# A change to a kernel

A Trainium2 kernel in Tile for eight cores. Each change is traced through the code before it is run; then its result is given, and at the end why.

## The inputs

From the reference program:

~~~python
D_MODEL = 1024
BATCH = 1
SEQ = 256
DEPTH = 2
GRID_W = 64
CTX_LEN = 256
N_BRANCH = 4
WA = 256
CONF_K = 31
NA_HEADS = 4
NA_HEAD_DIM = 64
WB = NA_HEADS * NA_HEAD_DIM
NA_WIN_ROWS = 8
NA_WIN_COLS = 16
ATTN_SCALE = NA_HEAD_DIM ** -0.5
WC = 256
SC_K = 3
WD = 256
HY_ORDER = 2
HY_SHORT_K = 3
HY_PE_BANDS = 16
HY_PE_DIM = 1 + 2 * HY_PE_BANDS
HY_FILT_HID = 64
HY_FAST_DECAY = 0.3
HY_SLOW_DECAY = 1.5
HY_DECAY_TARGET = 1e-2
D_FF = 2816
N_MOD = 9
LN_EPS = 1e-5
ALPHA = (2 * DEPTH) ** 0.25
BETA = (8 * DEPTH) ** -0.25
OFF_A = 0
OFF_Q = OFF_A + 2 * WA
OFF_K = OFF_Q + WB
OFF_V = OFF_K + WB
OFF_SB = OFF_V + WB
OFF_SC = OFF_SB + WC
OFF_SX = OFF_SC + WC
OFF_HV = OFF_SX + WC
OFF_G = OFF_HV + (1 + HY_ORDER) * WD
P_IN = OFF_G + N_BRANCH * D_MODEL
kernel_name = 'hybrid_conv_na_hyena_diffusion_block'
~~~

The reference program's inputs, by name, type and shape, before any split over the cores:

~~~text
x: bfloat16 [1, 256, 1024]
c: bfloat16 [1, 1024]
ctx: bfloat16 [1, 256, 1024]
c_ctx: bfloat16 [1024]
w_mod: bfloat16 [2, 1024, 9216]
b_mod: bfloat16 [2, 9216]
post_ln_g: bfloat16 [2, 3, 1024]
post_ln_b: bfloat16 [2, 3, 1024]
ffn_w_in: bfloat16 [2, 2, 1024, 5632]
ffn_w_out: bfloat16 [2, 2, 2816, 1024]
w_in: bfloat16 [2, 1024, 6912]
b_in: bfloat16 [2, 6912]
conf_dw_w: bfloat16 [2, 31, 256]
conf_dw_b: bfloat16 [2, 256]
conf_ln_g: bfloat16 [2, 256]
conf_ln_b: bfloat16 [2, 256]
conf_w_proj: bfloat16 [2, 256, 1024]
na_rpb: bfloat16 [2, 4, 15, 31]
na_w_proj: bfloat16 [2, 256, 1024]
sc_conv_w: bfloat16 [2, 3, 256]
sc_w_proj: bfloat16 [2, 256, 1024]
hy_sconv_w: bfloat16 [2, 3, 768]
hy_sconv_b: bfloat16 [2, 768]
hy_w1: bfloat16 [2, 33, 64]
hy_b1: bfloat16 [2, 64]
hy_w2: bfloat16 [2, 64, 64]
hy_b2: bfloat16 [2, 64]
hy_freq: bfloat16 [2, 2, 64]
hy_w3: bfloat16 [2, 64, 1024]
hy_bias: bfloat16 [2, 2, 256]
hy_w_proj: bfloat16 [2, 256, 1024]
w_out: bfloat16 [2, 1024, 1024]
b_out: bfloat16 [2, 1024]
~~~

## The kernel

This version passes the check below. Parts that the changes do not touch are left out, as marked.

~~~python
import math
import ml_dtypes
import numpy as np
import concourse.bass as bass
from concourse import mybir
from concourse.dve_ops import TENSOR_ADD_SAT
BF = mybir.dt.bfloat16
F32 = mybir.dt.float32
I32 = mybir.dt.int32
ALU = mybir.AluOpType
ACTF = mybir.ActivationFunctionType
AX = mybir.AxisListType
G = [list(range(8))]
ALL = ("core_a", "core_b", "hbm")
D = 1024
# ... lines 16 to 38 left out
def _consts():
# ... lines 40 to 42 left out
    P = np.cos(ang)
    Q = -np.sin(ang)
    alt = (-1.0) ** t
    Qn = Q.copy()
    Qn[:, 0] = alt
    fc = np.concatenate([P, Qn], 1).reshape(2, 128, 4, 128).transpose(1, 0, 2, 3)
    Px = P[:, :128].copy()
    Px[:, 0] = alt
    Qx = Q[:, :128].copy()
# ... lines 52 to 55 left out
    icp = (w[:, None] * P.T) / 512
    icq = (2 * Q.T) / 512
# ... lines 58 to 91 left out
def kernel(tc, ins, outs):
    nc = tc.nc
    C = {k: nc.inline_tensor(v, name="cst_" + k) for k, v in _consts().items()}
# ... lines 95 to 97 left out
    V, A, T, P = nc.vector, nc.scalar, nc.tensor, nc.gpsimd
    flow = {"n": 0, "q": [], "after": None}
    def depend(inst, on):
        tc.add_manual_dep(inst.ins, on.ins.name, mybir.DependencyInfo(mybir.DependencyClass.Sync, mybir.DependencyReason.DATA), reason="pacing")
# ... lines 102 to 114 left out
    with es:
        wp = es.enter_context(tc.sbuf_pool(name="wp", bufs=1))
        kp = es.enter_context(tc.sbuf_pool(name="kp", bufs=1))
        wk = es.enter_context(tc.sbuf_pool(name="wk", bufs=1))
        pm = es.enter_context(tc.psum_pool(name="pm", bufs=5))
        pq = es.enter_context(tc.psum_pool(name="pq", bufs=3))
        def mm_tile(name):
            return pm.tile([128, 512], F32, name=name, tag="mm")
        def sm_tile(name):
            return pq.tile([128, 512], F32, name=name, tag="sm")
        def dbg(name, ap, shape, dt):
            if DBG is not None:
                d = nc.dram_tensor("dbg_" + name, shape, dt)
                dma(out=d[tuple(slice(None) for _ in shape)], in_=ap)
                DBG[name] = d
        xrow = kp.tile([64, D], BF, name="xrow")
        dma(out=xrow[0:32, :], in_=ins["x"][0, :, :])
        dma(out=xrow[32:64, :], in_=ins["ctx"][0, :, :])
        cst = kp.tile([16, 128], BF, name="cst")
        dma(out=cst[0:8, :], in_=ins["c"][0, :].rearrange("(k p) -> k p", p=128))
        dma(out=cst[8:16, :], in_=ins["c_ctx"][:].rearrange("(k p) -> k p", p=128))
        ident = kp.tile([128, 128], BF, name="ident")
        dma(out=ident[:], in_=C["ident"][:, :])
        epsr = kp.tile([2, 128], BF, name="epsr")
        A.dma_start(out=epsr[:], in_=C["eps"][:, :])
        wma, wmb, SA, SB = {}, {}, {}, {}
        win, wo2, wA, wD, wC, wv, wg, wcf = {}, {}, {}, {}, {}, {}, {}, {}
# ... lines 142 to 158 left out
        def load_params(l, part=2):
            b_in = ins["b_in"]
            pdma, pp = (P.dma_start, pid_p) if l == 0 else (dma, pid)
            if part != 1:
# ... lines 163 to 174 left out
            if part == 0:
# ... lines 176 to 194 left out
        def load_ffn(l, i):
            t = wp.tile([128, 8, 2, HID], BF, name=f"win{l}{i}", tag="win", bufs=2)
# ... lines 197 to 201 left out
        def load_wo2(l, i):
            o = wp.tile([128, 3, D], BF, name=f"wo2{l}{i}", tag="wo2", bufs=2)
# ... lines 204 to 207 left out
        def load_mix(l):
# ... lines 209 to 226 left out
            wg[l] = wp.tile([128, 8, 4, 128], BF, name=f"wg{l}", tag="wg")
# ... lines 228 to 236 left out
            wout[l] = wp.tile([128, D], BF, name=f"wout{l}", tag="wout")
# ... lines 238 to 250 left out
        P.memset(onesf[:], 1.0)
        onerow = kp.tile([1, 128], BF, name="onerow")
        P.memset(onerow[:], 1.0)
# ... lines 254 to 256 left out
        def load_filt(l):
            pdma, pp = (P.dma_start, pid_p) if l == 0 else (dma, pid)
            if l == 0:
                pdma(out=zt[:], in_=C["z"][:, :])
                pdma(out=dec[:].rearrange("p a b c -> p (a b c)"),
                    in_=C["dec"][:, :, :, :, :].rearrange("p r a b c -> p r (a b c)")[:, bass.ds(pp, 1), :].rearrange("p r f -> p (r f)"))
# ... lines 263 to 285 left out
        def alltoall(dst, src, stream, pat):
            with tc.collective(replica_groups=G, shared_outs=[dst], sems=1, stream=stream) as cc:
                (r,) = cc.sems
                inc = cc.remote_dma_broadcast_einops(dst, src, remote_sem=r, rearrange=pat)
                cc.wait_inc(r, inc, acquire=[dst])
            return cc.last_trigger
        PA, PB = {}, {}
        PM = {}
        def prep_bmod(l):
            PM[l] = kp.tile([128, 16], F32, name=f"PM{l}")
            ps = pq.tile([128, 1024], BF, name="psp", tag="sm")
            T.transpose(ps[:, 0:16], SM[l][:], ident[0:16, 0:16])
            V.tensor_copy(out=PM[l][:], in_=ps[:, 0:16])
        def prep_pa(l):
            PA[l] = kp.tile([128, 128], F32, name=f"PA{l}")
            ps = pq.tile([128, 1024], BF, name="psp", tag="sm")
            T.transpose(ps[:, 0:128], SA[l][:], ident[:])
            V.tensor_copy(out=PA[l][:], in_=ps[:, 0:128])
        def prep_pb(l):
            PB[l] = kp.tile([128, 32], F32, name=f"PB{l}")
            ps = pq.tile([128, 1024], BF, name="psp", tag="sm")
            T.transpose(ps[:, 128:160], SB[l][:], ident[0:32, 0:32])
            V.tensor_copy(out=PB[l][:], in_=ps[:, 128:160])
        xf = {}
        ps = pq.tile([128, 1024], BF, name="psx", tag="sm")
        for k in range(8):
            T.transpose(ps[:, 64 * k : 64 * k + 64], xrow[:, 128 * k : 128 * k + 128], ident[0:64, 0:64])
        T.transpose(ps[:, 512:528], cst[:], ident[0:16, 0:16])
        for s in range(2):
            xf[s] = wk.tile([128, 8, 32], F32, name=f"x0{s}", tag=f"xn{s}")
# ... lines 316 to 323 left out
        mods, trig = {}, {}
        def mod_part(l, which):
            wt, nt, c0 = (wma[l], 2, 0) if which == 0 else (wmb[l], 7, 2)
            ps = sm_tile("psmod")
            for t in range(nt):
                for k in range(8):
                    T.matmul(ps[:, 2 * t : 2 * t + 2], lhsT=wt[:, k, 128 * t : 128 * t + 128], rhs=sv[:, k, :], start=(k == 0), stop=(k == 7))
            own = kp.tile([128, nt, 2], F32, name=f"mown{l}{which}")
            V.tensor_tensor(out=own[:], in0=ps[:, 0 : 2 * nt].rearrange("p (t s) -> p t s", s=2),
                            in1=PM[l][:, c0 : c0 + nt].unsqueeze(2).to_broadcast([128, nt, 2]), op=ALU.add)
            full = kp.tile([128, 8, nt * 2], F32, name=f"mall{l}{which}")
            trig["mod", l, which] = gather(full[:], own[:].rearrange("p t s -> p (t s)"), "m", "R p f -> S p R f")
            return full
        derived = {}
        def prep_mod_a(l):
            mods[l, 0] = mod_part(l, 0)
            derive_a(l)
        def derive_a(l):
            m = mods[l, 0][:].rearrange("p r (j s) -> p (r j) s", s=2)
            sc = kp.tile([128, 8, 2], F32, name=f"sc0{l}")
            V.tensor_scalar(out=sc[:], in0=m[:, 8:16, :], scalar1=1.0, scalar2=None, op0=ALU.add)
            for s in range(2):
                derived[l, "sh0", s] = m[:, 0:8, s]
                derived[l, "sc0", s] = sc[:, :, s]
        def prep_mod_b(l):
            mods[l, 1] = mod_part(l, 1)
            derive_b(l)
        def derive_b(l):
            m = mods[l, 1][:].rearrange("p r (j s) -> p (r j) s", s=2)
            q = kp.tile([128, 6, 8, 2], F32, name=f"scb{l}")
            for i, (mi, mul, add) in enumerate([(2, 0.25, 0.0), (4, 1.0, 1.0), (5, 0.5, 0.0), (7, 1.0, 1.0), (8, 0.25, 0.0)]):
                V.tensor_scalar(out=q[:, i], in0=m[:, (mi - 2) * 8 : (mi - 2) * 8 + 8, :], scalar1=mul, scalar2=add, op0=ALU.mult, op1=ALU.add)
            V.tensor_tensor(out=q[:, 5], in0=m[:, 24:32, :], in1=PA[l][:, 48:56].unsqueeze(2).to_broadcast([128, 8, 2]), op=ALU.mult)
            for s in range(2):
                derived[l, "g2", s] = q[:, 0, :, s]
                derived[l, "sc1", s] = q[:, 1, :, s]
                derived[l, "sh1", s] = m[:, 8:16, s]
                derived[l, "g5", s] = q[:, 2, :, s]
                derived[l, "sc2", s] = q[:, 3, :, s]
                derived[l, "sh2", s] = m[:, 32:40, s]
                derived[l, "g8", s] = q[:, 4, :, s]
                derived[l, "bo5", s] = q[:, 5, :, s]
# ... lines 366 to 407 left out
        def modulate_gather(s, xn, sc, sh, dst):
            m, r = stats(xn, ones1, 8, s)
            h = wk.tile([128, 8, 32], BF, name="h", tag=f"h{s}")
            li = affine(h[:], xn, m, r, sc, sh, s)
            tg = gather(dst, h[:].rearrange("p k t -> p (k t)"), f"s{s}", "R p f -> S p R f")
            return tg
        def residual(s, xn, bo=None):
            xs = wk.tile([128, 8, 32], F32, name="xs", tag=f"xs{s}")
            if bo is None:
                A.activation(out=xs[:], in_=xn, func=ACTF.Copy, scale=ALPHA)
            else:
# ... lines 419 to 427 stand in the diff
            y = wk.tile([128, 8, 32], F32, name="y", tag=f"y{s}")
            V.tensor_tensor(out=y[:], in0=ps[:, 0:256].rearrange("p (k t) -> p k t", k=8), in1=xs[s][:], op=ALU.add)
            yield
            m, r = stats(y[:], ones1, 8, s)
            x = wk.tile([128, 8, 32], F32, name="xn", tag=f"xn{s}")
            affine(x[:], y[:], m, r, PA[l][:, 8 * i : 8 * i + 8], PA[l][:, 24 + 8 * i : 32 + 8 * i], s)
            xn[s] = x
            yield
            if nxt is not None:
                l2, key, dst, bo = nxt
                modulate_gather(s, x[:], derived[l2, "sc" + key, s], derived[l2, "sh" + key, s], dst())
                xs[s] = residual(s, x[:], derived[l2, "bo5", s] if bo else None)
                yield
        def ffn_tile(s):
            return wk.tile([128, 8, 8, 32], BF, name="hF", tag=f"hF{s}", bufs=1)
        last = {}
        def out_proj(s, kts, gate, pool=None):
            prt = wk.tile([128, 8, 8, 32], BF, name="part", tag=f"part{s}", bufs=1)
            for m2 in range(4):
# ... lines 447 to 450 left out
                        T.matmul(po[:, 256 * mi : 256 * mi + 256], lhsT=lh[:, 128 * m : 128 * m + 128], rhs=rh, start=(j == 0), stop=(j == len(kts) - 1))
                for mi in range(2):
                    m = 2 * m2 + mi
                    src = po[:, 256 * mi : 256 * mi + 256].rearrange("p (r t) -> p r t", r=8)
                    if mi == 0:
                        last["a"] = A.activation(out=prt[:, :, m, :], in_=src, func=ACTF.Copy, scale=gate[:, m : m + 1])
# ... lines 457 to 466 stand in the diff
                V.tensor_copy(out=g[:], in_=derived[l, key, s])
                gates_c[l, key, s] = g
            return gates_c[l, key, s]
        def ffn_hid(s, l, i):
            hT = hF[s]
            hid = wk.tile([128, 3, 256], BF, name="hid", tag=f"hid{s}")
            hids[s] = hid
            for j, (o, m) in enumerate(KT):
# ... lines 475 to 479 left out
                th = wk.tile([128, 256], F32, name="th", tag="th", bufs=2)
                ia = A.activation(out=th[0:m], in_=pg[0:m, 256:512], func=ACTF.Tanh, scale=0.5)
                V.scalar_tensor_tensor(out=th[0:m], in0=th[0:m], scalar=1.0, in1=pg[0:m, 256:512], op0=ALU.add, op1=ALU.mult)
                iv = V.tensor_tensor(out=hid[0:m, j], in0=th[0:m], in1=pg[0:m, 0:256], op=ALU.mult)
                fill(ia, iv, 7)
                yield
        def ffn_out(s, l, i, key):
            hid = hids[s]
            yield from out_proj(s, [(wo2[l, i][0:m, j], hid[0:m, j]) for j, (o, m) in enumerate(KT)], gate_cols(l, key, s))
        def ffn(s, l, i, key):
            yield from ffn_hid(s, l, i)
            yield from ffn_out(s, l, i, key)
        def run(order, **gens):
            for c in order:
                if c in gens:
                    next(gens[c], None)
        def drain(*gens):
            for g in gens:
                for _ in g:
                    pass
        KPP, KQQ, dg3, dgc, Bt = {}, {}, {}, {}, {}
        def rr_sin(out, arg, tmp):
            V.tensor_scalar(out=tmp, in0=arg, scalar1=1.0 / (2 * math.pi), scalar2=12582912.0, op0=ALU.mult, op1=ALU.add)
            V.tensor_scalar(out=tmp, in0=tmp, scalar1=-12582912.0, scalar2=None, op0=ALU.add)
            V.scalar_tensor_tensor(out=arg, in0=tmp, scalar=-2 * math.pi, in1=arg, op0=ALU.mult, op1=ALU.add)
# ... lines 505 to 511 stand in the diff
                yield
            yield from filt_k(l, wf, h)
        def filt_w(l):
            wf = kp.tile([64, 3, 128], F32, name=f"wf{l}")
            V.tensor_copy(out=wf[0:33, 0, 0:64], in_=w1b[l][0:33, 0, :])
            V.tensor_copy(out=wf[:, 1, 0:64], in_=w1b[l][:, 1, :])
            V.tensor_copy(out=wf[:, 2, :], in_=w3b[l][:].rearrange("k q c -> k (q c)"))
            return wf
        def filt_h(l, i, wf, hp):
            h = wk.tile([64, 256], F32, name="fh", tag=f"fh{i}", bufs=1)
            tmp = wk.tile([64, 256], F32, name="ft", tag="fh2", bufs=1)
            ps = sm_tile("psh")
            if i == 0:
                T.matmul(ps[0:64, 0:256], lhsT=wf[0:33, 0, 0:64], rhs=zt[:], start=True, stop=True)
            else:
                T.matmul(ps[0:64, 0:256], lhsT=wf[:, 1, 0:64], rhs=hp[:], start=True, stop=True)
            ar = wk.tile([64, 256], F32, name="fa", tag="fh3", bufs=1)
# ... lines 529 to 531 left out
        def filt_k(l, wf, h):
            hk = wk.tile([128, 2, 2, 64], F32, name="hk", tag="fh2", bufs=1)
            for tt in range(2):
                ps = sm_tile("psk")
                T.matmul(ps[:, 0:128], lhsT=h[:, 128 * tt : 128 * tt + 128], rhs=wf[:, 2, :], start=True, stop=True)
# ... lines 537 to 539 left out
            yield
            sq = wk.tile([128, 2, 128], F32, name="fsq", tag="fh3", bufs=1)
# ... lines 542 to 545 left out
            yield
            nr = wk.tile([128, 128], F32, name="nr", tag="nr", bufs=1)
# ... lines 548 to 551 left out
            sd = wk.tile([128, 2, 2, 64], BF, name="sd", tag="sd", bufs=1)
            tm = wk.tile([128, 64], F32, name="ftm", tag="ftm", bufs=1)
# ... lines 554 to 566 left out
            yield
# ... lines 568 to 577 left out
        def d3_(l):
            d3 = kp.tile([128, 3, 128], BF, name=f"d3{l}")
            dg3[l] = d3
            for j in range(3):
                V.tensor_scalar(out=d3[:, j], in0=ident[:], scalar1=PB[l][:, 17 + j : 18 + j], scalar2=None, op0=ALU.mult)
        def diags(l):
            dc = kp.tile([128, 31, 2, 128], BF, name="dc", tag="dc")
            dgc[l] = dc
            for j in range(31):
                c = 56 + 2 * j
                fa.append((dc[:, j, 0], PA[l][:, c : c + 1]))
                fp.append((dc[:, j, 1], PA[l][:, c + 1 : c + 2]))
        fa, fp = [], []
        def fill_a(n):
            for _ in range(min(n, len(fa))):
                o, c = fa.pop(0)
                A.activation(out=o, in_=ident[:], func=ACTF.Copy, scale=c)
        def fill_p(n):
            for _ in range(min(n, len(fp))):
                o, c = fp.pop(0)
                P.tensor_tensor(out=o, in0=ident[:], in1=c.to_broadcast([128, 128]), op=ALU.mult)
        def fill(ia, iv, n):
            if fa:
                with tc.issue_after(ia.ins), tc.issue_after(iv.ins):
                    fill_a(n)
                    fill_p(n)
        def attn_bias(l):
            b = kp.tile([128, 4, 64], BF, name=f"bt{l}")
            Bt[l] = b
            half = pv % 2
            for ql in range(2):
                sl = slice(64 * ql, 64 * ql + 64)
                V.tensor_tensor(out=b[sl], in0=rp[l][sl, bass.ds(3 - ql - 2 * half, 4), :],
                                in1=msk[sl, 0, :].unsqueeze(1).to_broadcast([64, 4, 64]), op=ALU.mult)
            V.tensor_tensor(out=b[:], in0=b[:], in1=msk[:, 1, :].unsqueeze(1).to_broadcast([128, 4, 64]), op=ALU.add)
        hM = {}
        for s in range(2):
            hM[s] = kp.tile([128, 10, 8, 32], BF, name=f"hM{s}")
            P.memset(hM[s][:, 0], 0.0)
            P.memset(hM[s][:, 9], 0.0)
        c3 = {}
        for s in range(2):
            c3[s] = kp.tile([128, 258], BF, name=f"c3{s}")
            P.memset(c3[s][:], 0.0)
# ... lines 622 to 631 left out
        def kv(s, l):
            pk = mm_tile("pk")
            psC, psD = pk[:, 0:256], pk[:, 256:512]
            proj(psC, wC[l], s)
            proj(psD, wD[l], s)
            kT[s] = wk.tile([64, 256], BF, name="kT", tag=f"kT{s}")
            V.tensor_scalar(out=kT[s][:], in0=psC[64:128], scalar1=PB[l][64:128, 15:16], scalar2=None, op0=ALU.add)
            vD = wk.tile([128, 256], BF, name="vD", tag="vD")
            A.activation(out=vD[:], in_=psD, func=ACTF.Copy)
            transp_v(s, vD)
            yield
        def mixer(s, l):
            br = wk.tile([128, 256], BF, name="br", tag=f"br{s}", bufs=1)
            P.memset(br[64:128, 128:256], 0.0)
            half = pv % 2
            nk = 512 if s == 0 else 256
            hw = wk.tile([128, 8, 96], BF, name="hw", tag="Phw")
            V.tensor_copy(out=hw[:].rearrange("p k (r t) -> p r k t", r=3), in_=hM[s][:, bass.ds(pv, 3), :, :])
            hb = wk.tile([128, 2], F32, name="hb", tag="hb")
            V.tensor_scalar(out=hb[:], in0=PA[l][:, 126:128], scalar1=0.5, scalar2=None, op0=ALU.mult)
            hgb = wk.tile([128, 4], F32, name="hgb", tag="hgb")
            V.tensor_scalar(out=hgb[:], in0=PB[l][:, 9:13], scalar1=0.5, scalar2=None, op0=ALU.mult)
            pA, pC = mm_tile("pA"), mm_tile("pC")
            psA, psD, psC, psc = pA[:, 0:256], pA[:, 256:512], pC[:, 0:256], pC[:, 256:512]
            proj(psA, wA[l], s)
            for mt in range(4):
                for k in range(8):
                    T.matmul(psc[:, 64 * mt : 64 * mt + 62], lhsT=wcf[l][:, k, 128 * mt : 128 * mt + 128], rhs=hw[:, k, 17:79], start=(k == 0), stop=(k == 7))
            A.activation(out=c3[s][0:96, 1:257], in_=psA[0:96], func=ACTF.Identity, bias=PB[l][0:96, 13:14])
            tg = wk.tile([128, 2, 62], F32, name="tg", tag="tg", bufs=1)
            ua = wk.tile([128, 2, 62], F32, name="ua", tag="ua")
            u = wk.tile([128, 2, 62], BF, name="u", tag="u")
            for ct in range(2):
                A.activation(out=tg[:, ct], in_=psc[:, 64 * (2 + ct) : 64 * (2 + ct) + 62], func=ACTF.Tanh, scale=0.5, bias=hb[:, ct : ct + 1])
                V.scalar_tensor_tensor(out=ua[:, ct], in0=psc[:, 64 * ct : 64 * ct + 62], scalar=PA[l][:, 124 + ct : 125 + ct], in1=em[:], op0=ALU.add, op1=ALU.mult)
            V.scalar_tensor_tensor(out=u[:], in0=tg[:], scalar=1.0, in1=ua[:], op0=ALU.add, op1=ALU.mult)
            yield
            proj(psD, wD[l], s)
            proj(psC, wC[l], s)
            scx = wk.tile([128, 256], BF, name="scx", tag="scx", bufs=1)
            V.tensor_scalar(out=scx[96:128], in0=psD[96:128], scalar1=PB[l][96:128, 14:15], scalar2=None, op0=ALU.add)
            V.scalar_tensor_tensor(out=c3[s][96:128, 1:257], in0=psA[96:128], scalar=PB[l][96:128, 13:14], in1=scx[96:128], op0=ALU.add, op1=ALU.mult)
            vD = wk.tile([128, 256], BF, name="vD", tag="vD")
            A.activation(out=vD[:], in_=psD, func=ACTF.Copy)
            scb = wk.tile([128, 256], BF, name="scb", tag="scb", bufs=1)
            A.activation(out=scb[32:64], in_=psD[32:64], func=ACTF.Identity, bias=PB[l][32:64, 14:15])
            qT = wk.tile([64, 128], BF, name="qT", tag=f"qT{s}")
            V.tensor_scalar(out=qT[:], in0=pC[0:64, bass.ds(half * 128, 128)], scalar1=PB[l][0:64, 15:16], scalar2=0.125, op0=ALU.add, op1=ALU.mult)
            kT[s] = wk.tile([64, 256], BF, name="kT", tag=f"kT{s}")
            V.tensor_scalar(out=kT[s][:], in0=psC[64:128], scalar1=PB[l][64:128, 15:16], scalar2=None, op0=ALU.add)
            transp_v(s, vD)
            yield
            pq1 = sm_tile("pq1")
            pt, pf = pq1[:, 0:128], pq1[:, 256:512]
            for tt in range(2):
                for j in range(3):
                    T.matmul(pt[:, 64 * tt : 64 * tt + 64], lhsT=c3[s][:, 128 * tt + j : 128 * tt + j + 128], rhs=dg3[l][:, j, 0:64], start=(j == 0), stop=False)
                T.matmul(pt[:, 64 * tt : 64 * tt + 64], lhsT=onerow[:], rhs=srow[l][:], start=False, stop=True)
            z0 = wk.tile([128, 2, 32], BF, name="z0", tag="z0")
            x1 = wk.tile([128, 2, 32], F32, name="x1", tag="x1")
            ptv = pt.rearrange("p (a i c) -> p a i c", a=2, i=2)
            V.tensor_copy(out=z0[:], in_=ptv[:, :, 0])
            V.tensor_copy(out=x1[:], in_=ptv[:, :, 1])
            for j in range(3):
                T.matmul(pf[0:64], lhsT=dg3[l][:, j, 64:128], rhs=c3[s][:, j : j + 256], start=(j == 0), stop=(j == 2))
            x2 = wk.tile([32, 256], BF, name="x2", tag="x2", bufs=1)
            V.tensor_scalar(out=x2[:], in0=pf[0:32], scalar1=PB[l][64:96, 16:17], scalar2=None, op0=ALU.add)
            V.tensor_tensor(out=br[32:64, :], in0=scb[32:64], in1=pf[32:64], op=ALU.mult)
            yield
            def spectrum(z, o):
                pU = sm_tile("pU")
                for q in range(4):
                    for tt in range(2):
                        T.matmul(pU[:, 32 * q : 32 * q + 32], lhsT=fc[:, tt, q, :], rhs=z[:, tt], start=(tt == 0), stop=(tt == 1))
                t1 = wk.tile([128, 4, 32], F32, name="t1", tag="t1")
                t2 = wk.tile([128, 4, 32], F32, name="t2", tag="t2")
                Y = wk.tile([128, 4, 32], BF, name="Y", tag="Y")
                U = pU[:, 0:128].rearrange("p (q c) -> p q c", q=4)
                V.tensor_tensor(out=t1[:], in0=U, in1=KPP[l][:, o].rearrange("p a b c -> p (a b) c"), op=ALU.mult)
                V.tensor_tensor(out=t2[:, 0:2], in0=U[:, 2:4], in1=KQQ[l][:, o, 0], op=ALU.mult)
                V.tensor_tensor(out=t2[:, 2:4], in0=U[:, 0:2], in1=KQQ[l][:, o, 1], op=ALU.mult)
                V.tensor_tensor(out=Y[:], in0=t1[:], in1=t2[:], op=ALU.add)
                return Y
            Y = spectrum(z0, 0)
            yield
            psv = sm_tile("pscv")
            for ct in range(2):
                for j in range(31):
                    T.matmul(psv[:, 32 * ct : 32 * ct + 32], lhsT=dgc[l][:, j, ct], rhs=u[:, ct, j : j + 32], start=(j == 0), stop=(j == 30))
            cv = wk.tile([128, 2, 32], F32, name="cv", tag="cv")
            V.tensor_tensor(out=cv[:], in0=psv[:, 0:64].rearrange("p (a b) -> p a b", a=2), in1=PA[l][:, 118:120].unsqueeze(2).to_broadcast([128, 2, 32]), op=ALU.add)
            yield
            pgs, tgs = {}, []
            def gate_mm(b):
                if b % 2 == 0:
                    pgs[0] = mm_tile("pgt")
                pg = pgs[0][:, 256 * (b % 2) : 256 * (b % 2) + 256]
                proj(pg, wg[l][:, :, b, :], s)
                t = wk.tile([128, 256], BF, name=f"gt{b}", tag=f"gt{b}{s}", bufs=1)
                A.activation(out=t[:], in_=pg, func=ACTF.Tanh, scale=0.5, bias=hgb[:, b : b + 1])
                tgs.append(t)
            gate_mm(0)
            py = sm_tile("py")
            for tt in range(2):
                for q in range(4):
                    T.matmul(py[:, 32 * tt : 32 * tt + 32], lhsT=ic[:, q, 128 * tt : 128 * tt + 128], rhs=Y[:, q], start=(q == 0), stop=(q == 3))
            z1 = wk.tile([128, 2, 32], BF, name="z1", tag="z1")
            V.tensor_tensor(out=z1[:], in0=x1[:], in1=py[:, 0:64].rearrange("p (a c) -> p a c", a=2), op=ALU.mult)
            yield
            cm, cr = stats(cv[:], ones4, 2, s)
            b2 = lambda ap: ap.unsqueeze(1).to_broadcast([128, 2, 32])
            b3 = lambda ap: ap.unsqueeze(2).to_broadcast([128, 2, 32])
            V.tensor_tensor(out=cv[:], in0=cv[:], in1=b2(cm), op=ALU.subtract)
            V.scalar_tensor_tensor(out=cv[:], in0=cv[:], scalar=0.5, in1=b3(PA[l][:, 120:122]), op0=ALU.mult, op1=ALU.mult)
            V.tensor_tensor(out=cv[:], in0=cv[:], in1=b2(cr), op=ALU.mult)
            V.scalar_tensor_tensor(out=cv[:], in0=b3(PA[l][:, 122:124]), scalar=0.5, in1=cv[:], op0=ALU.mult, op1=ALU.add)
            ct_ = wk.tile([128, 2, 32], F32, name="ct_", tag="ct_")
            A.activation(out=ct_[:], in_=cv[:], func=ACTF.Tanh)
            co = wk.tile([128, 2, 32], BF, name="co", tag=f"co{s}")
            V.scalar_tensor_tensor(out=co[:], in0=ct_[:], scalar=1.0, in1=cv[:], op0=ALU.add, op1=ALU.mult)
            call = wk.tile([128, 8, 2, 32], BF, name="call", tag=f"call{s}", bufs=1)
            gather(call[:].rearrange("p r a t -> p r (a t)"), co[:].rearrange("p a t -> p (a t)"), f"c{s}", "R p f -> S p R f")
            yield
            pS = mm_tile("pS")
            if s == 0:
                T.matmul(pS[:, 0:256], lhsT=qT[:], rhs=kT[0][:], start=True, stop=False)
                T.matmul(pS[:, 0:256], lhsT=flip[:], rhs=Bt[l][:].rearrange("p a b -> p (a b)"), start=False, stop=True)
                T.matmul(pS[:, 256:512], lhsT=qT[:], rhs=kT[1][:], start=True, stop=True)
            else:
                T.matmul(pS[:, 0:256], lhsT=qT[:], rhs=kT[1][:], start=True, stop=True)
            mx = wk.tile([128, 4], F32, name="mx", tag=f"mx{s}")
            V.reduce_max(mx[:, 0:1], pS[:, 0:nk], axis=AX.X)
            V.tensor_scalar(out=mx[:, 1:2], in0=mx[:, 0:1], scalar1=-1.0, scalar2=None, op0=ALU.mult)
            Pm = wk.tile([128, 512], BF, name="Pm", tag="Pm", bufs=1)
            A.activation(out=Pm[:, 0:nk], in_=pS[:, 0:nk], func=ACTF.Exp, bias=mx[:, 1:2], accum_out=mx[:, 2:3])
            V.reciprocal(mx[:, 3:4], mx[:, 2:3])
            V.tensor_scalar(out=Pm[:, 0:nk], in0=Pm[:, 0:nk], scalar1=mx[:, 3:4], scalar2=None, op0=ALU.mult)
            yield
            gate_mm(1)
            Y = spectrum(z1, 1)
            yield
            pT = pm.tile([128, 4, 128], BF, name="pT", tag="mm")
            n4 = nk // 128
            for q in range(n4):
                T.transpose(pT[:, q], Pm[:, 128 * q : 128 * q + 128], ident[:])
            PT = wk.tile([128, 4, 128], BF, name="PT", tag="PT", bufs=1)
            V.tensor_copy(out=PT[:, 0:n4], in_=pT[:, 0:n4])
            yield
            gate_mm(2)
            pO = sm_tile("pO")
            vv = [vT[t][:].rearrange("p a b c -> p a (b c)") for t in ((0, 1) if s == 0 else (1,))]
            vs = [v_[:, tt] for v_ in vv for tt in range(2)]
            for q in range(n4):
                T.matmul(pO[64:128, 256:384], lhsT=vs[q], rhs=PT[:, q], start=(q == 0), stop=(q == n4 - 1))
            A.activation(out=br[64:128, 0:128], in_=pO[64:128, 256:384], func=ACTF.Identity, bias=PB[l][64:128, 20:21])
            yield
            for q in range(4):
                T.matmul(pO[0:32, 0:256], lhsT=Y[:, q], rhs=ic[:, q, :], start=(q == 0), stop=(q == 3))
            V.tensor_tensor(out=br[0:32, :], in0=x2[:], in1=pO[0:32, 0:256], op=ALU.mult)
            ball = wk.tile([128, 8, 256], BF, name="ball", tag=f"rcb{s}", bufs=1)
            gather(ball[:], br[:], f"s{s}", "R p f -> S p R f")
            yield
            gate_mm(3)
            yield
# ... lines 796 to 801 left out
            def comb(b, y):
                a = wk.tile([128, 256], BF, name=f"gb{b}", tag=f"gb{b}{s}", bufs=1)
# ... lines 804 to 809 left out
            yield
# ... lines 811 to 819 left out
            yield
            yield from out_proj(s, [(wout[l][:], mg[:])], gate_cols(l, "g5", s))
        ET = mybir.EngineType
        with tc.manual_schedule(engines={ET.PE, ET.Activation, ET.DVE}):
            prep_bmod(0)
            for s in (0, 1):
                hF[s] = ffn_tile(s)
                xs[s] = residual(s, xf[s][:])
            mods[0, 0] = mod_part(0, 0)
            flow["n"] = 4
            load_mod_b(0)
            prep_pa(0)
            diags(0)
            with tc.issue_after(trig["mod", 0, 0].ins):
# ... lines 834 to 837 left out
                yy[s] = wk.tile([128, 2, 8, 32], BF, name="yy8", tag=f"yy8{s}")
                V.tensor_copy(out=yy[s][:, 0], in_=xf[s][:])
                A.activation(out=yy[s][:, 1], in_=xf[s][:], func=ACTF.Square)
            for s in (0, 1):
                a, b = 32 * s, 64 + 32 * s
                for k in range(8):
                    T.matmul(ps[:, a : a + 32], lhsT=ones1[0][:], rhs=yy[s][:, 0, k, :], start=(k == 0), stop=(k == 7))
                T.matmul(ps[:, b : b + 32], lhsT=epsr[:], rhs=two1[:], start=True, stop=False)
                for k in range(8):
                    T.matmul(ps[:, b : b + 32], lhsT=ones1[1][:], rhs=yy[s][:, 1, k, :], start=False, stop=(k == 7))
            ms2 = wk.tile([128, 64], F32, name="ms2", tag="x1")
            A.activation(out=ms2[:], in_=ps[:, 0:64], func=ACTF.Square)
            st2 = wk.tile([128, 4, 32], F32, name="st2", tag="t1")
            V.tensor_copy(out=st2[:, 0:2], in_=ps[:, 0:64].rearrange("p (a b) -> p a b", a=2))
            fill_a(31)
            xc = {}
            v2 = wk.tile([128, 64], F32, name="v2", tag="ua")
            V.custom_op(TENSOR_ADD_SAT, out=v2[:], in0=ps[:, 64:128], in1=ms2[:], s0=-EPS, s1=-3.0e38)
            for s in (0, 1):
                xc[s] = wk.tile([128, 8, 32], F32, name="n", tag=f"n{s}")
            V.tensor_tensor(out=xc[0][:], in0=xf[0][:], in1=bm(st2[:, 0]), op=ALU.subtract)
# ... lines 859 to 861 left out
            derive_a(0)
            for s in (0, 1):
# ... lines 864 to 866 left out
                trig[s] = gather(hF[s][:].rearrange("p r k t -> p r (k t)"), h[:].rearrange("p k t -> p (k t)"), f"s{s}", "R p f -> S p R f")
                if s == 0:
                    V.tensor_tensor(out=xc[1][:], in0=xc[1][:], in1=bm(st2[:, 3]), op=ALU.mult)
            with tc.issue_after(trig[1].ins):
# ... lines 871 to 873 left out
            H0, H1 = ffn_hid(0, 0, 0), ffn_hid(1, 0, 0)
            run("H", H=H0)
            mods[0, 1] = mod_part(0, 1)
            with tc.issue_after(trig["mod", 0, 1].ins):
                load_filt(0)
                fill_p(12)
            run("hhHH", h=H0, H=H1)
            flow["after"] = trig["mod", 0, 1]
            fc = kp.tile([128, 2, 4, 128], BF, name="fc")
            dma(out=fc[:], in_=C["fc"][:, :, :, :])
            fx = kp.tile([128, 2, 2, 128], BF, name="fx")
            dma(out=fx[:], in_=C["fx"][:, :, :, :])
            ic = kp.tile([128, 4, 256], BF, name="ic")
            dma(out=ic[:], in_=C["ic"][:, :, :])
            flip = kp.tile([128, 128], BF, name="flip")
            dma(out=flip[:], in_=C["flip"][:, :])
            msk = kp.tile([128, 2, 64], BF, name="msk")
            dma(out=msk[:], in_=C["mask"][:, :, :])
            em = kp.tile([128, 62], BF, name="em")
            dma(out=em[:], in_=C["em"][:, :, :][:, bass.ds(pid, 1), :].rearrange("p r f -> p (r f)"))
# ... lines 894 to 904 left out
            load_ffn(1, 1)
            flow["n"] = 0
            derive_b(0)
            drain(ffn_out(0, 0, 0, "g2"))
        hmv = lambda s: hM[s][:, 1:9].rearrange("p r k t -> p r (k t)")
        def new_hF(s):
# ... lines 911 to 990 stand in the diff
            for k in range(8):
                T.transpose(po[:, k], xb[:, k], ident[:])
            xo = wk.tile([32, D], BF, name="xo", tag="rcb1")
            V.tensor_copy(out=xo[:], in_=po[:].rearrange("p k c -> p (k c)"))
            for hh, tg in ((0, "wcf"), (1, "wg")):
                xall = wp.tile([32, 8, 512], BF, name=f"xall{hh}", tag=tg)
                gather(xall[:], xo[:, 512 * hh : 512 * hh + 512], f"s{hh}", "R p f -> S p R f")
                dma(out=outs[0][0, :, 512 * hh : 512 * hh + 512].rearrange("(r p) f -> p r f", p=32), in_=xall[:])
~~~

## The check

Each version is built for the chip and then run in the instruction-level simulator with its race detector on. The run must end, and the outputs must be finite and agree with the reference within bounds. A version can fail by a data race, a semaphore race, a deadlock, NaN or inf, wrong values, a read of memory that it has not written, or a refusal by the build. The simulator fills memory that was never written with NaN and refuses most reads of bytes that still belong to an earlier tile. Tile gives a tile its slot at its first write; tiles of one tag take their slots in the order in which the code first writes them, while other ready work may be reordered; a deadlock over slots is found when the kernel is built.

## Change 1, to the kernel above

~~~diff
--- before.py
+++ after.py
@@ -419,9 +419,7 @@
                 V.scalar_tensor_tensor(out=xs[:], in0=xn, scalar=ALPHA, in1=bt(bo), op0=ALU.mult, op1=ALU.add)
             return xs
         def post(s, l, i, nxt=None):
-            rc = wk.tile([128, 8, 256], BF, name="rc", tag=f"rcb{s}", bufs=1)
-            alltoall(rc[:], part[s], f"s{s}", "R p S f -> S p R f")
-            yield
+            rc = rcs[s]
             ps = sm_tile("pssum")
             for r in range(8):
                 T.matmul(ps[:, 0:256], lhsT=ident[:], rhs=rc[:, r, :], start=(r == 0), stop=(r == 7))
@@ -457,10 +455,11 @@
                     else:
                         last["v"] = V.tensor_scalar(out=prt[:, :, m, :], in0=src, scalar1=gate[:, m : m + 1], scalar2=None, op0=ALU.mult)
                 if m2 == 3:
-                    part[s] = prt[:].rearrange("p r m t -> p r (m t)")
+                    rcs[s] = wk.tile([128, 8, 256], BF, name="rc", tag=f"rcb{s}", bufs=1)
+                    alltoall(rcs[s][:], prt[:].rearrange("p r m t -> p r (m t)"), f"s{s}", "R p S f -> S p R f")
                 yield
         gates_c, hids = {}, {}
-        hF, xs, xn, part = {}, {}, {}, {}
+        hF, xs, xn, rcs = {}, {}, {}, {}
         def gate_cols(l, key, s):
             if (l, key, s) not in gates_c:
                 g = kp.tile([128, 8], F32, name=f"gc{l}{key}{s}")
@@ -505,7 +504,8 @@
             V.tensor_scalar(out=arg, in0=arg, scalar1=3.1415925, scalar2=-3.1415925, op0=ALU.min, op1=ALU.max)
             A.activation(out=out, in_=arg, func=ACTF.Sin)
         def filters(l):
-            wf = filt_w(l)
+            with tc.issue_after(last["v"].ins):
+                wf = filt_w(l)
             h = None
             for i in range(2):
                 h = filt_h(l, i, wf, h)
@@ -911,80 +911,60 @@
             hF[s] = ffn_tile(s)
             return hF[s][:].rearrange("p r k t -> p r (k t)")
         with tc.manual_schedule(engines={ET.PE}):
-            P0 = post(0, 0, 0, (0, "1", lambda: hmv(0), True))
-            next(P0)
-            run("H", H=H1)
-            prep_pb(0)
-            d3_(0)
-            F0 = filters(0)
-            O1 = ffn_out(1, 0, 0, "g2")
-            run("OFPOFOP", P=P0, O=O1, F=F0)
-            drain(O1, H1)
-            P1 = post(1, 0, 0, (0, "1", lambda: hmv(1), True))
-            next(P1)
-            with tc.issue_after(last["v"].ins):
-                attn_bias(0)
-            run("FPFQFQ", P=P0, Q=P1, F=F0)
-            drain(P0)
-            m, M = mixer(0, 0), mixer(1, 0)
-            run("mFmmQmm", m=m, Q=P1, F=F0)
-            drain(F0)
-            drain(P1)
-            run("MmMmmm", m=m, M=M)
-            run("mmMmMmmM", m=m, M=M)
-            run("mMmmmmmmm", m=m, M=M)
-            drain(m)
-            P0 = post(0, 0, 1, (0, "2", lambda: new_hF(0), False))
-            next(P0)
-            run("MMMPMMPMMMP", M=M, P=P0)
-            prep_pa(1)
-            prep_pb(1)
-            d3_(1)
-            prep_bmod(1)
-            drain(P0)
-            L0 = ffn(0, 0, 1, "g8")
-            run("MMMLMMMMM", M=M, L=L0)
-            drain(M)
-            P1 = post(1, 0, 1, (0, "2", lambda: new_hF(1), False))
-            next(P1)
-            run("LLQLQLLL", L=L0, Q=P1)
-            drain(L0)
-            P0 = post(0, 0, 2, (1, "0", lambda: new_hF(0), False))
-            next(P0)
-            mods[1, 0] = mod_part(1, 0)
-            mods[1, 1] = mod_part(1, 1)
-            diags(1)
-            derive_a(1)
-            derive_b(1)
-            run("QPP", P=P0, Q=P1)
-            drain(P1)
-            C1 = ffn(1, 0, 1, "g8")
-            run("CCCP", P=P0, C=C1)
-            drain(C1, P0)
-            P1 = post(1, 0, 2, (1, "0", lambda: new_hF(1), False))
-            next(P1)
-            L0 = ffn(0, 1, 0, "g2")
-            F1 = filters(1)
-            run("LQLFLQLLQLL", L=L0, Q=P1, F=F1)
-            drain(L0)
-            P0 = post(0, 1, 0, (1, "1", lambda: hmv(0), True))
-            next(P0)
-            drain(P1)
-            C1 = ffn(1, 1, 0, "g2")
-            run("CPCPCFCCCCFPFFF", P=P0, C=C1, F=F1)
-            drain(C1, P0, F1)
-            P1 = post(1, 1, 0, (1, "1", lambda: hmv(1), False))
-            next(P1)
-            while fa:
-                fill(last["a"], last["v"], 7)
-            with tc.issue_after(last["v"].ins):
-                attn_bias(1)
-            m = mixer(0, 1)
-            run("mQmmQmmQ", m=m, Q=P1)
-            drain(P1, kv(1, 1), m)
-            P0 = post(0, 1, 1, (1, "2", lambda: new_hF(0), False))
-            drain(P0, ffn(0, 1, 1, "g8"))
-            drain(post(0, 1, 2))
+            def lat():
+                yield from post(0, 0, 0, (0, "1", lambda: hmv(0), True))
+                yield from mixer(0, 0)
+                yield from post(0, 0, 1, (0, "2", lambda: new_hF(0), False))
+                yield from ffn(0, 0, 1, "g8")
+                yield from post(0, 0, 2, (1, "0", lambda: new_hF(0), False))
+                yield from ffn(0, 1, 0, "g2")
+                yield from post(0, 1, 0, (1, "1", lambda: hmv(0), True))
+                yield from mixer(0, 1)
+                yield from post(0, 1, 1, (1, "2", lambda: new_hF(0), False))
+                yield from ffn(0, 1, 1, "g8")
+                yield from post(0, 1, 2)
+            def context():
+                yield from H1
+                yield from ffn_out(1, 0, 0, "g2")
+                yield from post(1, 0, 0, (0, "1", lambda: hmv(1), True))
+                yield from mixer(1, 0)
+                yield from post(1, 0, 1, (0, "2", lambda: new_hF(1), False))
+                yield from ffn(1, 0, 1, "g8")
+                yield from post(1, 0, 2, (1, "0", lambda: new_hF(1), False))
+                yield from ffn(1, 1, 0, "g2")
+                yield from post(1, 1, 0, (1, "1", lambda: hmv(1), False))
+                yield from kv(1, 1)
+            def side():
+                prep_pb(0)
+                d3_(0)
+                yield from filters(0)
+                with tc.issue_after(last["v"].ins):
+                    attn_bias(0)
+                yield
+                with tc.issue_after(last["v"].ins):
+                    prep_pa(1)
+                    prep_pb(1)
+                    d3_(1)
+                    prep_bmod(1)
+                yield
+                mods[1, 0] = mod_part(1, 0)
+                mods[1, 1] = mod_part(1, 1)
+                diags(1)
+                yield
+                derive_a(1)
+                derive_b(1)
+                yield from filters(1)
+                with tc.issue_after(last["v"].ins):
+                    attn_bias(1)
+                yield
+            L, S, C = lat(), side(), context()
+            for part in (
+                "CSCLCCLCSLSCSCLCLSLSLLLLCCCCCLCCCLCLCLCCLSCLCLCLCLCLCLLCLCLS",
+                "CSLLLCCCLLCLCLCCSLSLCSCLSCSLLLCCCLLCLCLCCLLCCLCLLCLLLLLLLLLL",
+                "LLLLLLLLLLLLLLLLLL",
+            ):
+                run(part, L=L, S=S, C=C)
+            drain(S, C, L)
             xb = wk.tile([128, 8, 32], BF, name="xb", tag="h1")
             V.tensor_copy(out=xb[:], in_=xn[0][:])
             po = pm.tile([32, 8, 128], BF, name="pfin", tag="mm")
~~~

### Trace

1. The hunks, in order.
 - `post`: the `rc` allocation, its `alltoall` and the first `yield` go; it reads `rcs[s]`.
 - `out_proj`, at `m2 == 3`: allocates `rc` (tag `rcb{s}`, bufs=1) and issues the `alltoall` there.
 - The dict `part` becomes `rcs`.
 - `filters`: `filt_w` goes under `issue_after(last["v"].ins)`.
 - Driver: the hand-interleaved `run`/`drain` calls become three generators `lat` (L), `context` (C) and `side` (S), stepped by three strings. This changes the issue order of every mixer tile in `wk` and of the PSUM tags `mm` and `sm`.

2. `rcs`: is it written before it is read? `drain(ffn_out(0, 0, 0, "g2"))` reaches `m2 == 3` for s=0 before the first `post(0, 0, 0)`. In `context`, `ffn_out(1, 0, 0)` precedes `post(1, 0, 0)`. Each later `post` follows an `out_proj` of the same s. The `ball` tile of the same tag belongs to the same s and its gather precedes the mixer's `out_proj`. The name and slot order hold.

3. `filters`: `last["v"]` is set in the drained `out_proj`, at `mi == 1`, before S first runs. No missing name.

4. Steps per generator. `post` with `nxt` now yields 3 times. `ffn_hid` yields 3 (`hid` is `[128, 3, 256]`, one per `KT` entry); `out_proj` yields 4. H1 has done two steps ("hhHH"), so one is left. The mixer's printed yields, call them m1, m2, ...: m1 after `u`; m2 after `transp_v`; m3 after `br[32:64]`; m4 first `spectrum`; m5 `cv`; m6 `gate_mm(0)` and `z1`; m7 the `call` gather; m8 `Pm`; m9 `gate_mm(1)` and `spectrum(z1, 1)`; m10 `PT`; m11 `gate_mm(2)` and the attention output; m12 the `pO[0:32]` matmuls that read `Y`; m13 `gate_mm(3)`. No line is left out between m1 and m13.
 So `mixer(0, 0)` starts at L4 (m1=L4, m9=L12, m12=L15, m13=L16). C1 ends H1, C2 to C5 are `ffn_out`, C6 to C8 `post`; `mixer(1, 0)` starts at C9 (m4=C12, m6=C14, m9=C17, m12=C20, m13=C21).

5. First string, by position, in tens: `CSCLCCLCSL SCSCLCLSLS LLLLCCCCCL CCCLCLCLCC LSCLCLCLCL CLCLLCLCLS`. Positions 1 to 24 take C to C8, L to L10 and S to S6. Then 25-29 are C9-C13, 30 is L11, 31-33 are C14-C16, 34 is L12, 35 is C17, 36 L13, 37 C18, 38 L14, 39 C19, 40 C20, 41 L15, 42 S7, 43 C21, 44 L16.

6. Are producers traced before consumers? S1 at 2 writes `d3`, used by L6 at 19. S6 at 20 runs the tail of `filters(0)` and `attn_bias(0)`; the first `spectrum` is L7 at 21. `kT[1]` comes from C10 at 26 and is read at L11, position 30. S9 (`derive_a(1)`) is the second step of string two, before L35 and C40. All 31 entries of `diags(1)` can be popped by the twelve later `ffn_hid` steps before `mixer(0, 1)` at 7 each, so dropping `while fa` leaves none over. No missing name here.

7. The two mixers share tags that lack `{s}`, in `wk` with bufs=1. Is each lifetime closed before the other mixer's write?
 - `u`: s=0 is last read at m5=L8 (22); s=1 writes at C9 (25). Closed.
 - `x1`: s=0 is read at m6=L9 (23); s=1 writes at C11 (27). Closed.
 - `Pm`: s=0 is written at L11 (30) and transposed at m10=L13 (36); s=1's m8 is C16 (33), three positions before. Open.
 - `Y`, first use: s=0 is 21 to 23; s=1 is 28 to 31. Closed before L12 at 34.
 - `Y`, second use: `Y = spectrum(z1, 1)` for s=0 at L12 (34), read by `T.matmul(pO[0:32, 0:256], lhsT=Y[:, q], ...)` at L15 (41). For s=1 it is written at C17 (35) and read at C20 (40). Open.

8. Following `Y`. There is one slot, and first writes go in code order: s=0 at 34, then s=1 at 35. The s=1 write, `V.tensor_tensor(out=Y[:], ...)`, needs the s=0 tile released, which needs all its readers, the L15 matmuls among them. Those are PE instructions at position 41. The block is under `manual_schedule(engines={ET.PE})`, so PE keeps the written order. At position 40 PE holds the C20 matmuls, which read the s=1 `Y`. Hence: matmul at 40 waits for the s=1 `Y` write; that write waits for the s=0 slot; the slot waits for the matmul at 41; that matmul is behind 40. This is a closed cycle, and VectorE reordering cannot open it.

9. Following `Pm`. The s=1 write at C16 (33) waits for the s=0 transposes at L13 (36). The s=1 transposes are m10=C18 (37), behind 36. PE can pass 33 to 36 as far as `Pm` is concerned. No cycle from this tag alone: it is a delay.

10. `hgb` is likewise bufs=1. s=0 writes it at L4 and reads it in each `gate_mm`, the last at L16 (44). s=1 writes it at C9 (25), so that write waits for 44. The C14 activation of `gate_mm(0)` (31) needs the s=1 `hgb`. C17's `gate_mm(1)` writes the other half of the same `pgt` bank. The Trainium skill's PSUM page says a PE write and an engine read of one bank and quadrant must be kept apart, so this matmul at 35 must follow the activation. It then waits on PE work at 44, behind it. That is a second cycle.

11. Did the removed order avoid this? There the strings give M6 only after m13 and m15 (`"mmMmMmmM"`, then `"mMmm..."`), and M4 only after m12. So `hgb` was free before M's first gate and `Y` before M's first spectrum. The new string runs M9 before m12 and M6 before m13, without changing bufs or tags.

12. Could an unseen line undo it? The left-out mixer lines come after m13, and the tags, the PE order and the readers are printed. A miscount of one C step does not rescue `hgb`: C17 is nine positions ahead of L16.

13. Weighing. The `rcs` move and `issue_after` close. The slot cycles on `Y` and `hgb` follow from the issue order itself, on every schedule, and precede any simulated value. The forecast is that the build finds a slot deadlock inside the interleaved layer-0 mixers.

Verdict before the run: it deadlocks (chance of passing: 4 in 100).

### Result

The version deadlocked.

~~~text
concourse.bass_interp.DeadlockException: Deadlock detected!
Tile br_3343 (needed by I-3344, InstMemset from kernel.py::645) is waiting for a slot of tag 'br0' of pool 'wk' (bufs=1); all of that tag's slots are held by br_1107.
Tile hgb_1479 (needed by I-1480, InstTensorScalarPtr from kernel.py::653) is waiting for a slot of tag 'hgb' (without tag= or offset=, a tile's tag is its name) of pool 'wk' (bufs=1); all of that tag's slots are held by hgb_1113.
Tile x2_1580 (needed by I-1581, InstTensorScalarPtr from kernel.py::698) is waiting for a slot of tag 'x2' (without tag= or offset=, a tile's tag is its name) of pool 'wk' (bufs=1); all of that tag's slots are held by x2_1308.
Tile wg1_741 (needed by I-742, InstDMACopy from kernel.py::103) is waiting for a slot of tag 'wg' of pool 'wp' (bufs=1); all of that tag's slots are held by wg0_628.
Tile Pm_1745 (needed by I-1746, InstActivation from kernel.py::766) is waiting for a slot of tag 'Pm' (without tag= or offset=, a tile's tag is its name) of pool 'wk' (bufs=1); all of that tag's slots are held by Pm_1671.
If the tiles on a line above must be live at the same time, raise bufs= for their tag or give some of them another tag.
Core 0, ins I-743, InstDMACopy from kernel.py::103 deadlocked waiting for instruction I-742, InstDMACopy from kernel.py::103 to start in instruction I-743
Core 0, ins I-744, InstDMACopy from kernel.py::103 deadlocked waiting for instruction I-743, InstDMACopy from kernel.py::103 to start in instruction I-744
Core 0, ins I-749, InstDMACopy from kernel.py::103 deadlocked waiting for instruction I-745, InstDMACopy from kernels/t
~~~

## Trying a fix

Steps 8 and 10 found it: `hgb_1479` at line 653 waits for `hgb_1113`; `Pm_1745` and `wg1_741` queue behind. `x2_1580` likewise spans m3 to m12. The strings must place C11 beside L15, C12 after it, and C14 after L16; new tags would spend uncounted SBUF.

~~~diff
--- before.py
+++ after.py
@@ -960,7 +960,7 @@
             L, S, C = lat(), side(), context()
             for part in (
-                "CSCLCCLCSLSCSCLCLSLSLLLLCCCCCLCCCLCLCLCCLSCLCLCLCLCLCLLCLCLS",
-                "CSLLLCCCLLCLCLCCSLSLCSCLSCSLLLCCCLLCLCLCCLLCCLCLLCLLLLLLLLLL",
-                "LLLLLLLLLLLLLLLLLL",
+                "CSCLCCLCSLSCSCLCLSLSLLLLCCLLLLCLCLLCLCLLLLCCCLCCLCCCLS",
+                "CCCLCCLLCLCLLLCSLLCCCCCCCSL",
+                "LCLSLCLLCLLCLCLCSCCCCSLSSLCLLCLLC",
             ):
                 run(part, L=L, S=S, C=C)
~~~

Now `Y`, `Pm` and `hgb` of s=0 are last read before PE work of s=1 needs them, and `x2` waits only for the L15 matmuls, which need nothing of s=1. S7 moves behind C21, so layer 1 loads queued behind `wg1` cannot block it. No space is added. The step counts assume 19 yields per mixer; a hidden yield would shift the later steps, and a race from the moved `alltoall` could still show. Chance of passing: 77 in 100.

The patched version passed the check.

The run confirms that an order without the rings passes; the patched version was not run on a chip. The patch cures the fault but adds more order than these rings need, with less interleaving of the two mixers. "The strings must place" is false: for these rings it is enough that C17 follows L16, which also puts C20 behind L15; tags with `{s}` on `hgb` and `Y` would also open them. `x2` is a delay, not a ring. Moving S7 guesses at left-out loads.

## Why change 1 failed

Tile releases a slot only after every access to the tile that holds it. Under `manual_schedule(engines={ET.PE})` the last reader in the first stream must therefore not stand behind PE work that needs the second stream's tile. The older order kept the waits on shared tags from closing a ring: `run` gave M its sixth step only after m's fifteenth.

On a chip. The build stops while the instructions are being ordered, so no program exists and nothing reaches a chip.

The trace in hindsight. Step 10 decided it: its `hgb` cycle is the one the message supports, with positions 25, 31, 35 and 44 recounted and right.

The `Y` cycle of step 8 also follows from the code, but no `Y` tile is listed, likely because PE had already stopped at 35; it was not run alone. In the patched version C12 comes after L15, so the latent `Y` is read before the context stream first writes its own. Step 9 rightly kept `Pm` as a delay. Step 7 did not examine `x2`, written at 27 and still read by the latent stream at 41. It also left out `z1` (written at 31, latent read at 34) and `PT` (written at 37, latent read at 38); both are delays, because PE reads the context tiles only at 35 and 39. The unprinted mixer lines belong to steps after m13 and decide nothing in these rings.

To carry over. When two generators of one function are interleaved more finely under a fixed PE order, list each single-slot tag without a stream index. Check that the first stream's last reader does not stand behind PE work that needs the second stream's tile.
